# A change to a kernel

A Trainium2 kernel in raw Bass. Each change is traced through the code before it is run; then its result is given, and at the end why.

## The inputs

From the reference program:

~~~python
D_MODEL = 1024
BATCH = 1
SEQ = 4096
DEPTH = 1
HEAD_DIM = 64
SB_WIDTH = D_MODEL // 2
SB_HEADS = SB_WIDTH // HEAD_DIM
LRU_WIDTH = D_MODEL // 4
LRU_BLOCKS = LRU_WIDTH // HEAD_DIM
XA_WIDTH = D_MODEL // 4
XA_HEADS = XA_WIDTH // HEAD_DIM
D_MIX = SB_WIDTH + LRU_WIDTH + XA_WIDTH
N_MEM = 256
CONV_WIDTH = 4
LRU_C = 8.0
Q_BLOCK = 128
EPS = 1e-6
IN_SPLITS = (SB_WIDTH, SB_WIDTH, SB_WIDTH, SB_WIDTH, LRU_WIDTH, LRU_WIDTH, XA_WIDTH, XA_WIDTH)
D_IN = 4 * SB_WIDTH + 2 * LRU_WIDTH + 2 * XA_WIDTH
kernel_name = 'hymba_style_stickbreak_rglru_memxattn'
_drawn_inputs = setup_inputs
def setup_inputs(seed: int = 0) -> dict:
    key = jax.random.key(seed)
    ks = jax.random.split(key, 20)
    f32 = jnp.float32
    def gain(k, shape):
        return 1.0 + 0.02 * jax.random.normal(k, shape, f32)
    u = jax.random.uniform(ks[12], (DEPTH, LRU_WIDTH), f32, minval=0.9, maxval=0.999)
    a0 = u ** (1.0 / LRU_C)
    return {
        'x': jax.random.normal(ks[0], (BATCH, SEQ, D_MODEL), f32),
        'mem': jax.random.normal(ks[1], (BATCH, N_MEM, D_MODEL), f32),
        'norm_g': gain(ks[2], (DEPTH, D_MODEL)),
        'w_in': jax.random.normal(ks[3], (DEPTH, D_MODEL, D_IN), f32) * D_MODEL ** -0.5,
        'sb_q_g': gain(ks[4], (DEPTH, HEAD_DIM)),
        'sb_k_g': gain(ks[5], (DEPTH, HEAD_DIM)),
        'conv_w': jax.random.normal(ks[6], (DEPTH, CONV_WIDTH, LRU_WIDTH), f32) * CONV_WIDTH ** -0.5,
        'conv_b': 0.01 * jax.random.normal(ks[7], (DEPTH, LRU_WIDTH), f32),
        'w_rg': jax.random.normal(ks[8], (DEPTH, LRU_BLOCKS, HEAD_DIM, HEAD_DIM), f32) * HEAD_DIM ** -0.5,
        'b_rg': 0.01 * jax.random.normal(ks[9], (DEPTH, LRU_WIDTH), f32),
        'w_ig': jax.random.normal(ks[10], (DEPTH, LRU_BLOCKS, HEAD_DIM, HEAD_DIM), f32) * HEAD_DIM ** -0.5,
        'b_ig': 0.01 * jax.random.normal(ks[11], (DEPTH, LRU_WIDTH), f32),
        'lru_lambda': jnp.log(a0) - jnp.log1p(-a0),
        'xa_q_g': gain(ks[13], (DEPTH, HEAD_DIM)),
        'xa_k_g': gain(ks[14], (DEPTH, HEAD_DIM)),
        'mem_g': gain(ks[15], (DEPTH, D_MODEL)),
        'w_mem_kv': jax.random.normal(ks[16], (DEPTH, D_MODEL, 2 * XA_WIDTH), f32) * D_MODEL ** -0.5,
        'w_out': jax.random.normal(ks[17], (DEPTH, D_MIX, D_MODEL), f32) * D_MIX ** -0.5,
    }
def setup_inputs(seed=0):
    import zlib
    import numpy as np
    out = dict(_drawn_inputs(seed))
    spreads = {}
    factors = {'norm_g': 5.681,
     'sb_q_g': 8.0,
     'sb_k_g': 8.0,
     'conv_b': 12.635,
     'b_rg': 64.0,
     'b_ig': 64.0,
     'xa_q_g': 8.0,
     'xa_k_g': 8.0,
     'mem_g': 8.0}
    for name, (base, spread) in spreads.items():
        noise = np.random.default_rng([zlib.crc32(name.encode()), seed]).standard_normal(out[name].shape)
        drawn = base * np.exp(spread * noise) if base else spread * noise
        out[name] = __import__('jax').numpy.asarray(drawn.astype(out[name].dtype))
    for name, factor in factors.items():
        out[name] = (out[name] * factor).astype(out[name].dtype)
    return out
~~~

## The kernel

This version passes the check below. Parts that the changes do not touch are left out, as marked.

~~~python
from contextlib import ExitStack
import numpy as np
import concourse.bass as bass
from concourse import mybir
F32 = mybir.dt.float32
F16 = mybir.dt.float16
BF16 = mybir.dt.bfloat16
I32 = mybir.dt.int32
U32 = mybir.dt.uint32
ALU = mybir.AluOpType
ACT = mybir.ActivationFunctionType
AX = mybir.AxisListType
RMAX = bass.bass_isa.ReduceOp.max
P = 128
# ... lines 15 to 21 left out
def hybrid_layer(nc, x, mem, norm_g, w_in, sb_q_g, sb_k_g, conv_w, conv_b, w_rg, b_rg, w_ig, b_ig,
                 lru_lambda, xa_q_g, xa_k_g, mem_g, w_mem_kv, w_out, out):
    S, D = x.shape[1], x.shape[2]
    NT = S // P
    KD = D // P
    GC = 512
    HD = sb_q_g.shape[1]
    HS = D // 2 // HD
    HX = D // 4 // HD
    NM = mem.shape[1]
    MT = NM // P
    LW = conv_w.shape[2]
# ... lines 34 to 40 stand in the diff
    ORDER = [G_Q, G_K, G_XA, G_LRU, G_SG, G_V]
    OC = D // GC
# ... lines 43 to 49 left out
    k_kept = nc.dram_tensor("k_kept", (NT, P, HS // 2, P), F32, kind="Internal").ap()
    v_kept = nc.dram_tensor("v_kept", (NT, P, 2, GC), F16, kind="Internal").ap()
    gate_kept = nc.dram_tensor("gate_kept", (NT, P, GC), F32, kind="Internal").ap()
    carry_kept = nc.dram_tensor("carry_kept", (NT, P, HS), F32, kind="Internal").ap()
    ctx = ExitStack()
    with ctx:
        def sb(name, shape, dt=F32):
            return ctx.enter_context(nc.sbuf_tensor(name, shape, dt))
        def sem(name):
# ... lines 59 to 68 stand in the diff
        x_res = sb("x_res", [P, D])
        y_hi = sb("y_hi", [P, KD, P], F16)
        y_lo = sb("y_lo", [P, KD, P], F16)
        q_raw = sb("q_raw", [P, HS, HD])
        k_raw = sb("k_raw", [P, HS, HD])
# ... lines 74 to 80 stand in the diff
        turned = sb("turned", [P, 2, 2 * HB, P], F16)
        turned_f32 = turned[:, :, :, :].rearrange("p a c t -> p (a c t)").bitcast(F32).rearrange("p (c t) -> p c t", t=P)
        squares = turned[:, 0, :, :].rearrange("p c t -> p (c t)").bitcast(F32)
# ... lines 84 to 93 left out
        ident = sb("ident", [P, P])
        restart = sb("restart", [P, HB * SEG], BF16)
# ... lines 96 to 99 left out
        gk = sb("gk", [P, 1])
# ... lines 101 to 119 left out
        ss_m = sb("ss_m", [P, MT * HX])
        rs_m = sb("rs_m", [P, MT * HX])
# ... lines 122 to 127 stand in the diff
        go_on = sb("go_on", [P, 1], I32)
        mx = sb("mx", [P, HX])
        neg_mx = sb("neg_mx", [P, HX])
# ... lines 131 to 147 left out
        bank = [ctx.enter_context(nc.psum_tensor(f"bank{i}", [P, GC], F32)) for i in range(8)]
        PROJ = bank[0:2]
        SCORE = bank[2:4]
# ... lines 151 to 158 stand in the diff
            mixed den_done rden_done gx_done y_mixed y_steps y_scaled turned_y y_hi_done y_lo_done
            x_sq x_rs_mid x_rs x_scaled turned_x x_hi_done x_lo_done out0_read out_ready left_done
            halo""".split()
# ... lines 162 to 164 left out
        x_loaded = sem("x_loaded")
# ... lines 166 to 171 stand in the diff
        kv_loaded = sem("kv_loaded")
# ... lines 173 to 186 left out
        fail_ones = sem("fail_ones")
# ... lines 188 to 201 left out
        def have(eng, signal, tile, each=1, short=0, ahead_of_loop=False):
            if not isinstance(tile, int) or tile >= 0:
                eng.wait_ge(signal, each * (tile + 1) - short)
                if ahead_of_loop or (not isinstance(tile, int) and eng.engine.name in alone):
                    eng.sem_inc(passed, 1)
        def have_dma(eng, signal, tile):
            have(eng, signal, tile, 16)
# ... lines 209 to 212 left out
        def steps(eng, body):
            for n in (-1, 0, 1):
                body(n, n % 2)
            with eng.Fori(1, NT // 2 - 1) as pair:
                body(2 * pair, 0)
# ... lines 218 to 224 stand in the diff
        far_kv = sem("far_kv")
        far_loaded = sem("far_loaded")
        far_stored = sem("far_stored")
# ... lines 228 to 240 stand in the diff
        consts = [0]
        block = ctx.enter_context(nc.Block())
        @block.sync
        def _(sp):
            def load_chunk(c):
                st = STAGE[c]
                before = [b for b in range(c) if STAGE[b] == st]
                if before:
                    sp.wait_ge(w_lo, before[-1] + 1)
                src = w_in_g[ORDER[c]] if c < 6 else w_out_g[c - 6]
                sp.dma_start(stage[st], src).then_inc(stage_loaded[st], 16)
            sp.dma_start(xy[:, :], x_t[0]).then_inc(x_loaded, 16)
# ... lines 253 to 257 left out
            sp.dma_start(mem_raw, mem_v).then_inc(mem_loaded, 16)
            sp.dma_start(mem_gain, mem_g[0:1, :].to_broadcast([P, D])).then_inc(mem_loaded, 16)
            sp.dma_start(kv_raw, w_kv_v).then_inc(kv_loaded, 16)
# ... lines 261 to 269 left out
            for dst, src in loads:
                sp.dma_start(dst, src, allow_slow_non_contiguous=True).then_inc(const_loaded, 16)
            sp.wait_ge(zeroed, 1)
            for dst, src in ((rg_blocks, w_rg), (ig_blocks, w_ig)):
                for b in range(LW // HD):
                    r = (b % 2) * HD
                    sp.dma_start(dst[r:r + HD, b // 2, r:r + HD], src[0, b]).then_inc(const_loaded, 16)
            n_const = 16 * (len(loads) + 2 * (LW // HD))
            consts[0] = n_const
            def keep(name, dst, src, tile, ready):
                for signal in ready:
                    have(sp, signal, tile)
                sp.dma_start(dst[tile], src).then_inc(kept[name], 16)
            def body(n, p):
                X, A, B, C = stages(n)
                q = 1 - p
                if C:
                    sp.dma_start(x_res[:, :], x_t[n - 2]).then_inc(res_loaded, 16)
                if B:
# ... lines 289 to 297 stand in the diff
                    sp.dma_start(xy[:, :], x_t[n + 1]).then_inc(x_loaded, 16)
                if isinstance(n, int) and n == 0:
                    for c in range(3, CH):
                        load_chunk(c)
                if A:
                    have_dma(sp, kept["gate"], n - 1)
# ... lines 304 to 309 stand in the diff
                    have_dma(sp, stored, n - 2)
            steps(sp, body)
            def row(i, w, before, n_steps):
                for dst, src in ((q_t[:, :, :], q_kept[i]), (gate[:, 0, 0:GC], gate_kept[i]),
# ... lines 314 to 321 stand in the diff
                sp.dma_start(out_t[i], x_res[:, :]).then_inc(far_stored, 16)
                have(sp, far_stored, w, 16)
            rest(sp, row)
        @block.gpsimd
        def _(pool):
            pool.memset(ident[:, :], 0.0).then_inc(ident_zero, 1)
            pool.memset(rg_blocks[:, :, :], 0.0)
# ... lines 329 to 336 stand in the diff
            pool.memset(restart[:, :].rearrange("p (h s) -> p h s", s=SEG)[:, :, HW:SEG], 1.0)
            pool.affine_select(out=ident[:, :], in_=ident[:, :], compare_op=ALU.not_equal, fill=1.0, base=0,
                               pattern=[[-1, P]], channel_multiplier=1).then_inc(const_made, 1)
            def chunk_max(c):
                pool.wait_ge(w_top, c + 1)
# ... lines 342 to 356 left out
            def body(n, p):
                X, A, B, C = stages(n)
                first = isinstance(n, int) and n == 0
                if first:
# ... lines 361 to 363 left out
                        chunk_max(c)
# ... lines 365 to 378 stand in the diff
                    pool.tensor_scalar(rs[:, :], ss[:, :], 1.0 / HD, EPS, ALU.mult, ALU.add).then_inc(s["rs_mid"], 1)
                    have(pool, s["rs_mid"], n)
                    pool.tensor_tensor(rs[:, :], rs[:, :], mhalf_c[:, :].to_broadcast([P, 20]), ALU.pow
# ... lines 382 to 392 left out
                if X:
# ... lines 394 to 397 left out
                    have(pool, s["x_rs_mid"], n + 1)
# ... lines 399 to 404 stand in the diff
            pool.partition_all_reduce(left_all[:, :], left_max[:, :], P, RMAX).then_inc(left_top_all, 1)
        @block.scalar
        def _(act):
# ... lines 408 to 413 left out
            def lru_exp():
                act.wait_ge(lam_abs, 1)
                act.activation(tiny[:, 1, :], tiny[:, 0, :], ACT.Exp, scale=-1.0).then_inc(lam_exp, 1)
            def memory_values(m):
                at = slice(m * HX * HD, (m + 1) * HX * HD)
# ... lines 419 to 421 left out
                act.activation(mk_squares[:, at], SCORE[m][:, 0:HX * HD], ACT.Square).then_inc(m_kv_sq, 1)
            def chunk_high(c):
                act.wait_ge(w_factor, c + 1)
                if c < 6:
# ... lines 426 to 428 left out
                    for k in range(KD):
                        last = act.activation(w_pair[:, g, 0, k, :], stage[STAGE[c]][:, k, :], ACT.Copy,
                                              scale=g_scaled[:, c % 2, k:k + 1])
# ... lines 432 to 435 left out
            def turned_high(signal):
                for b in range(2):
                    last = act.activation(turned[:, 0, 4 * b:4 * b + 4, :], TURN[b][:, :].rearrange("p (c t) -> p c t", t=P),
                                          ACT.Copy, scale=WTOP)
                last.then_inc(signal, 1)
            def body(n, p):
                X, A, B, C = stages(n)
# ... lines 443 to 447 left out
                    chunk_high(1)
# ... lines 449 to 456 stand in the diff
                    act.activation(q_raw[:, :, :], PROJ[0][:, :].rearrange("p (h d) -> p h d", d=HD), ACT.Copy,
                                   scale=unscale[:, G_Q:G_Q + 1])
                    act.activation(squares, PROJ[0][:, :], ACT.Square, scale=unscale[:, G_Q:G_Q + 1]
# ... lines 460 to 477 stand in the diff
                    act.activation(k_raw[:, :, :], PROJ[1][:, :].rearrange("p (h d) -> p h d", d=HD), ACT.Copy,
                                   scale=unscale[:, G_K:G_K + 1])
                    act.activation(squares, PROJ[1][:, :], ACT.Square, scale=unscale[:, G_K:G_K + 1]
                                   ).then_inc(s["k_read"], 1)
                if first:
                    chunk_high(3)
                    for m in range(MT):
# ... lines 485 to 492 stand in the diff
                    have(act, s["y_mixed"], n - 2)
                    u = unscale[:, G_XA:G_XA + 1]
                    act.activation(xq_raw[:, :, :], PROJ[0][:, 0:HX * HD].rearrange("p (h d) -> p h d", d=HD), ACT.Copy,
                                   scale=u)
# ... lines 497 to 501 left out
                if B:
                    have(act, s["gates_done"], n - 1)
                    have(act, s["h_done"], n - 2)
                    for g, (dst, bias) in enumerate(((rec_g, brg), (in_g, big))):
                        for h in range(LH):
                            at = (g * LH + h) * P
# ... lines 508 to 515 left out
                if B:
# ... lines 517 to 519 left out
                    for h in range(LH):
                        act.activation(tanh_l[:, h, :], rec_g[:, h, :], ACT.Tanh, scale=rate[:, h:h + 1])
# ... lines 522 to 528 stand in the diff
                                              bias=neg_mx[:, h:h + 1], scale=ZSCALE, accum_out=den[:, h:h + 1])
                    last.then_inc(s["p_done"], 1)
# ... lines 531 to 535 left out
                if A:
                    have(act, proj_done[3], n)
                    u = unscale[:, G_LRU:G_LRU + 1]
                    act.activation(lx_raw[:, :], PROJ[1][:, 0:LW], ACT.Copy, scale=u)
                    act.activation(gate[:, p, D // 2:D // 2 + LW], PROJ[1][:, LW:GC], ACT.Sigmoid, scale=u
# ... lines 541 to 554 stand in the diff
                    have(act, proj_done[4], n)
# ... lines 556 to 566 stand in the diff
                    have(act, s["turned_p"], n - 1)
                    act.activation(turned_f32[:, 0:4, :], TURN[0][:, :].rearrange("p (c t) -> p c t", t=P), ACT.Copy
# ... lines 569 to 578 left out
            def row(i, w, before, n_steps):
                with act.Fori(0, n_steps) as j:
                    u = before + j
                    have(act, far["scored"], u)
                    for odd in range(2):
                        z = SCORE[odd][:, :].rearrange("p (h s) -> p h s", s=P)
                        act.activation(fail[:, odd::2, 0:P], z, ACT.Sigmoid, scale=-ZSCALE)
                        last = act.activation(take[:, odd::2, 0:P], z, ACT.Sigmoid, scale=ZSCALE)
                    last.then_inc(far["sigmoids"], 1)
                    have(act, far["turned"], u)
                    turned_high(far["t_act"])
                    have(act, far["summed"], u)
                have(act, far_row["turned_y"], w)
                act.activation(y_hi[:, 0:4, :], TURN[0][:, :].rearrange("p (c t) -> p c t", t=P), ACT.Copy
                               ).then_inc(far_row["hi"], 1)
            rest(act, row)
        @block.vector
        def _(dve):
# ... lines 597 to 678 left out
            def memory_keys():
                for m in range(MT):
                    dve.wait_ge(m_kv_sq, m + 1)
                    at = slice(m * HX * HD, (m + 1) * HX * HD)
                    dve.tensor_reduce(ss_m[:, m * HX:(m + 1) * HX], mk_squares[:, at].rearrange("p (h d) -> p h d", d=HD),
                                      AX.X, ALU.add).then_inc(m_kv_sum, 1)
            def memory_keys_norm():
                dve.wait_ge(m_rs, 2)
                heads = mk_raw.rearrange("p (h d) -> p h d", d=HD)
# ... lines 688 to 696 left out
            def turned_low(signal):
                for b in range(2):
                    last = dve.scalar_tensor_tensor(turned[:, 1, 4 * b:4 * b + 4, :],
                                                    TURN[b][:, :].rearrange("p (c t) -> p c t", t=P), WTOP,
                                                    turned[:, 0, 4 * b:4 * b + 4, :], ALU.mult, ALU.subtract)
                last.then_inc(signal, 1)
            def body(n, p):
                X, A, B, C = stages(n)
# ... lines 705 to 714 left out
                if B:
                    have(dve, s["turned_qk"], n - 1)
                    have_dma(dve, kept["q"], n - 2)
                    dve.tensor_scalar(q_t[:, :, :], TURN[0][:, :].rearrange("p (c t) -> p c t", t=P), gq[:, :], None,
                                      ALU.mult).then_inc(s["q_evac"], 1)
# ... lines 720 to 723 left out
                    dve.tensor_copy(conv_in[:, :, TAPS - 1:], SMALL[:, 2 * P:4 * P].rearrange("p (h t) -> p h t", t=P)
                                    ).then_inc(s["xqc_evac"], 1)
# ... lines 726 to 737 left out
                def head_sums(signal, done, at, heads):
                    have(dve, signal, n)
# ... lines 740 to 757 stand in the diff
                                             ALU.mult, ALU.mult).then_inc(done, 1)
                if A:
                    head_sums(s["q_read"], s["q_sum"], 0, HS)
                if first:
# ... lines 762 to 769 stand in the diff
                    next_chunk(3)
                    memory_keys()
                    lru_start()
# ... lines 773 to 783 stand in the diff
                    head_sums(s["xa_read"], s["xq_sum"], 2 * HS, HX)
                    silu(s["xa_read"], s["gate_x"], PROJ[0][:, HX * HD:GC], slice(D - HX * HD, D), G_XA)
# ... lines 786 to 788 left out
                if B:
# ... lines 790 to 795 left out
                    dve.tensor_scalar(neg_mx[:, :], mx[:, :], -ZSCALE, None, ALU.mult).then_inc(s["neg_done"], 1)
# ... lines 797 to 810 left out
                if B:
# ... lines 812 to 816 left out
                    flat = "p h t -> p (h t)"
                    dve.scalar_tensor_tensor(beta[:, :, :].rearrange(flat), tanh_l[:, :, :].rearrange(flat), -2.0,
                                             beta[:, :, :].rearrange(flat), ALU.mult, ALU.mult).then_inc(s["beta_steps"], 1)
# ... lines 820 to 823 left out
                if first:
                    chunk_factor(6)
                    chunk_low(6)
# ... lines 827 to 834 stand in the diff
                    have(dve, s["u_done"], n - 1)
                    for h in range(LH):
# ... lines 837 to 844 stand in the diff
                    if isinstance(n, int) and n < 0:
# ... lines 846 to 904 left out
            dve.wait_ge(s["left_done"], NT)
            dve.tensor_reduce(left_max[:, :], left[:, :], AX.X, ALU.max).then_inc(left_top, 1)
            dve.wait_ge(left_top_all, 1)
# ... lines 908 to 918 stand in the diff
                        last = dve.tensor_tensor_scan(flat, flat, restart[:, 0:P], carry[:, 0, h:h + 1], ALU.mult, ALU.max)
                    last.then_inc(far["scanned"], 1)
                    have(dve, far["ends"], u)
                    have(dve, far["scanned"], u)
                    dve.tensor_copy(carry[:, 0, :], fail[:, :, 0])
                    dve.tensor_tensor(take[:, :, 0:P], take[:, :, 0:P], fail[:, :, 1:P + 1], ALU.mult
                                      ).then_inc(far["weights"], 1)
# ... lines 926 to 928 left out
                    dve.tensor_tensor(xy[:, 0:GC], xy[:, 0:GC], HEADS[:, :], ALU.add).then_inc(far["added"], 1)
# ... lines 930 to 933 left out
                dve.tensor_reduce(y_max[:, :], xy[:, 0:GC], AX.X, ALU.max, apply_absolute_value=True).then_inc(far_row["steps"], 1)
# ... lines 935 to 943 left out
                dve.tensor_scalar(xy[:, 0:GC], xy[:, 0:GC], y_inv[:, :], TOP, ALU.mult, ALU.mult).then_inc(far_row["scaled"], 1)
                have(dve, far_row["hi"], w)
                dve.tensor_tensor(y_lo[:, 0:4, :], TURN[0][:, :].rearrange("p (k t) -> p k t", t=P), y_hi[:, 0:4, :],
                                  ALU.subtract).then_inc(far_row["lo"], 1)
                have(dve, far_row["products"], w)
                for c in range(OC):
# ... lines 950 to 955 stand in the diff
            pe.wait_ge(const_made, 1)
# ... lines 957 to 985 left out
            def body(n, p):
                X, A, B, C = stages(n)
# ... lines 988 to 1002 left out
                if B:
# ... lines 1004 to 1014 left out
                    for c in range(LH):
# ... lines 1016 to 1043 stand in the diff
                    for h in range(HX):
                        r = slice((h % 2) * HD, (h % 2 + 1) * HD)
# ... lines 1046 to 1049 left out
                    for g, blocks in enumerate((rg_blocks, ig_blocks)):
                        for h in range(LH):
                            at = (g * LH + h) * P
# ... lines 1053 to 1066 left out
                def turn_weights(src, signal):
                    for i in range(8):
# ... lines 1069 to 1104 stand in the diff
                    have(pe, s["y_hi_done"], n - 2)
# ... lines 1106 to 1133 left out
            def row(i, w, before, n_steps):
                have(pe, far_loaded, w, 64, ahead_of_loop=True)
                with pe.Fori(0, n_steps) as j:
                    u = before + j
                    have(pe, far_kv, u, 32)
                    for h in range(HS):
                        r = slice((h % 2) * HD, (h % 2 + 1) * HD)
                        last = pe.matmul(SCORE[h % 2][:, (h // 2) * P:(h // 2 + 1) * P], q_t[r, h // 2, :],
                                         k_t[r, 0, h // 2, :], start=True, stop=True)
                    last.then_inc(far["scored"], 1)
                    have(pe, far["weights"], u)
                    for h in range(HS):
                        last = pe.transpose(TURN[h // 4][:, (h % 4) * P:(h % 4 + 1) * P], take[:, h, 0:P], ident[:, :])
                    last.then_inc(far["turned"], 1)
                    have(pe, far["t_act"], u)
                    have(pe, far["t_dve"], u)
                    for h in range(HS):
                        cols = slice(h * HD, (h + 1) * HD)
                        pe.matmul(HEADS[:, cols], turned[:, 0, h, :], v_sb[:, 0, 0, cols], start=True, stop=False)
                        pe.matmul(HEADS[:, cols], turned[:, 0, h, :], v_sb[:, 0, 1, cols], start=False, stop=False)
                        last = pe.matmul(HEADS[:, cols], turned[:, 1, h, :], v_sb[:, 0, 0, cols], start=False, stop=True)
                    last.then_inc(far["summed"], 1)
                    have(pe, far["added"], u)
                have(pe, far_row["scaled"], w)
                for k in range(4):
                    last = pe.transpose(TURN[0][:, k * P:(k + 1) * P], xy[:, k * P:(k + 1) * P], ident[:, :])
                last.then_inc(far_row["turned_y"], 1)
                have(pe, far_row["lo"], w)
                for c in range(OC):
                    for k in range(4):
                        pe.matmul(PROJ[c][:, :], y_hi[:, k, :], wo_pair[:, c, 0, k, :], start=k == 0, stop=False)
                        pe.matmul(PROJ[c][:, :], y_hi[:, k, :], wo_pair[:, c, 1, k, :], start=False, stop=False)
                        last = pe.matmul(PROJ[c][:, :], y_lo[:, k, :], wo_pair[:, c, 0, k, :], start=False, stop=k == 3)
                last.then_inc(far_row["products"], 1)
                have(pe, far_row["result"], w)
# ... lines 1169 to 1185 left out
~~~

## The check

Each version is built for the chip and then run in the instruction-level simulator with its race detector on. The run must end, and the outputs must be finite and agree with the reference within bounds. A version can fail by a data race, a semaphore race, a deadlock, NaN or inf, wrong values, a read of memory that it has not written, or a refusal by the build. The simulator fills memory that was never written with NaN and refuses most reads of bytes that still belong to an earlier tile.

## Change 1, to the kernel above

~~~diff
--- before.py
+++ after.py
@@ -34,7 +34,8 @@
     LH = LW // P
     TAPS = conv_w.shape[1]
     ZSCALE = HD ** -0.5
-    HW = 2 * P
+    HALF = P // 2
+    HW = P
     SEG = HW + 1
     HB = HS // 2
     G_Q, G_K, G_V, G_SG, G_LRU, G_XA = range(6)
@@ -59,10 +60,13 @@
             return ctx.enter_context(nc.semaphore(name))
         w_pair = sb("w_pair", [P, 6, 2, KD, GC], F16)
         wo_pair = sb("wo_pair", [P, OC, 2, KD, GC], F16)
-        fail_g = sb("fail_and_take", [P, HS * SEG + HS * HW])
+        fail_g = sb("fail_and_take", [P, HS * SEG + HS * HW + HX * NM + 2 * GC])
         fail = fail_g[:, 0:HS * SEG].rearrange("p (h s) -> p h s", s=SEG)
         take = fail_g[:, HS * SEG:HS * SEG + HS * HW].rearrange("p (h s) -> p h s", s=HW)
-        probs = fail[:, 0:HX, 0:NM]
+        at = HS * SEG + HS * HW
+        probs = fail_g[:, at:at + HX * NM].rearrange("p (h m) -> p h m", m=NM)
+        at += HX * NM
+        v_back = fail_g[:, at:at + 2 * GC].bitcast(F16).rearrange("p (b a n) -> p b a n", b=2, a=2)
         xy = sb("xy", [P, D])
         x_hi = sb("x_hi", [P, KD, P], F16)
         x_lo = sb("x_lo", [P, KD, P], F16)
@@ -74,7 +78,7 @@
         xq_raw = sb("xq_raw", [P, HX, HD])
         lx_raw = sb("lx_raw", [P, LW])
         v_sb = sb("v_sb", [P, 2, 2, GC], F16)
-        k_t = sb("k_t", [P, 2, HS // 2, P])
+        k_t = sb("k_t", [P, 2, HS // 2, HALF + P])
         q_t = sb("q_t", [P, HS // 2, P])
         xq_t = sb("xq_t", [P, HX // 2, P])
         gate = sb("gate", [P, 2, D])
@@ -122,6 +126,8 @@
         ss_x = sb("ss_x", [P, 1])
         rs_x = sb("rs_x", [P, 1])
         carry = sb("carry", [P, 2, HS])
+        done_keys = sb("done_keys", [P, 1])
+        new_keys = sb("new_keys", [P, 1])
         left = sb("left", [P, HS])
         left_max = sb("left_max", [P, 1])
         left_all = sb("left_all", [P, 1])
@@ -151,8 +157,7 @@
         TURN = bank[4:6]
         SMALL = bank[6]
         HEADS = bank[7]
-        names = """turned_qk q_evac k_evac xqc_evac scores0 scores1 sig0 sig1 masked0 masked1 scan0 scan1
-            w0 w1 turned_w0 turned_w1 w0_act w0_dve w1_act w1_dve heads0 heads1
+        names = """turned_qk q_evac k_evac xqc_evac scores sig masked scan w turned_w w_act w_dve heads
             q_read k_read xa_read lru_read sg_read v_hi v_read q_sum k_sum xq_sum rs_mid rs_done normed
             gate_x gate_l gate_sb xa_scores mx_done neg_done p_done turned_p p_act p_dve
             conv gates_done gates_read tanh_done beta_steps ui_done beta_done u_done h_done
@@ -166,6 +171,8 @@
         res_loaded = sem("res_loaded")
         stored = sem("stored")
         kept = {k: sem(k + "_kept") for k in ("q", "k", "v", "gate", "carry")}
+        v_back_old = sem("v_back_old")
+        v_back_new = sem("v_back_new")
         const_loaded = sem("const_loaded")
         gain_loaded = sem("gain_loaded")
         mem_loaded = sem("mem_loaded")
@@ -218,7 +225,7 @@
                 body(2 * pair + 1, 1)
             for n in range(NT - 2, NT + 2):
                 body(n, n % 2)
-        step_names = "scored sigmoids ends scanned weights turned t_act t_dve summed added".split()
+        step_names = "scored sigmoids cut ends scanned weights turned t_act t_dve summed added fresh".split()
         far = {n: sem("far_" + n) for n in step_names}
         row_names = "zero gated steps scaled turned_y hi lo products result".split()
         far_row = {n: sem("far_row_" + n) for n in row_names}
@@ -228,13 +235,15 @@
         left_top = sem("left_top")
         left_top_all = sem("left_top_all")
         go_on_set = sem("go_on_set")
+        keys_set = sem("keys_set")
         def rest(eng, row):
             eng.wait_ge(go_on_set, 1)
             flag = eng.value_load(go_on[0:1, 0:1])
             with eng.If(flag > 0):
                 with eng.Fori(0, NT // 2 - 1) as r:
-                    row(r + 2, 2 * r, (NT - 1) * r, r + 1)
-                    row(NT - 1 - r, 2 * r + 1, (NT - 1) * r + r + 1, NT - 2 - r)
+                    row(r + 1, 2 * r, NT * r, r + 1)
+                    row(NT - 1 - r, 2 * r + 1, NT * r + r + 1, NT - 1 - r)
+                row(NT // 2, NT - 2, NT * (NT // 2 - 1), NT // 2)
             eng.end_ifs()
         CH = 6 + OC
         STAGE = [0, 1, 2, 0, 1, 2, 1, 2]
@@ -289,9 +298,9 @@
                     have_dma(sp, kept["q"], n - 2)
                     have_dma(sp, kept["k"], n - 2)
                     keep("q", q_kept, q_t[:, :, :], n - 1, [s["q_evac"]])
-                    keep("k", k_kept, k_t[:, q, :, :], n - 1, [s["k_evac"]])
+                    keep("k", k_kept, k_t[:, q, :, HALF:], n - 1, [s["k_evac"]])
                     have_dma(sp, kept["carry"], n - 2)
-                    keep("carry", carry_kept, carry[:, q, :], n - 1, [s["w1"]])
+                    keep("carry", carry_kept, carry[:, q, :], n - 1, [s["w"]])
                 if X and not (isinstance(n, int) and n < 0):
                     have(sp, s["turned_y"], n - 2)
                     have(sp, s["turned_x"], n)
@@ -304,6 +313,13 @@
                     have_dma(sp, kept["v"], n - 1)
                     keep("gate", gate_kept, gate[:, p, 0:GC], n, [s["gate_sb"]])
                     keep("v", v_kept, v_sb[:, p, :, :], n, [s["v_read"]])
+                    if isinstance(n, int) and n == 0:
+                        sp.wait_ge(fail_ones, 1)
+                    have(sp, s["heads"], n - 1)
+                    have_dma(sp, v_back_old, n - 1)
+                    have_dma(sp, v_back_new, n - 1)
+                    sp.dma_start(v_back[HALF:P, p, :, :], v_sb[0:HALF, p, :, :]).then_inc(v_back_old, 16)
+                    sp.dma_start(v_back[0:HALF, q, :, :], v_sb[HALF:P, p, :, :]).then_inc(v_back_new, 16)
                 if C:
                     have(sp, s["out_ready"], n - 2)
                     sp.dma_start(out_t[n - 2], x_res[:, :]).then_inc(stored, 16)
@@ -314,8 +330,8 @@
                                  (carry[:, 0, :], carry_kept[i]), (x_res[:, :], out_t[i])):
                     sp.dma_start(dst, src).then_inc(far_loaded, 16)
                 with sp.Fori(0, n_steps) as j:
-                    key = nc.s_assert_within(i - 2 - j, 0, NT - 3)
-                    sp.dma_start(k_t[:, 0, :, :], k_kept[key]).then_inc(far_kv, 16)
+                    key = nc.s_assert_within(i - 1 - j, 0, NT - 2)
+                    sp.dma_start(k_t[:, 0, :, HALF:], k_kept[key]).then_inc(far_kv, 16)
                     sp.dma_start(v_sb[:, 0, :, :], v_kept[key]).then_inc(far_kv, 16)
                     have(sp, far["summed"], before + j)
                 have(sp, far_row["result"], w)
@@ -329,8 +345,7 @@
             pool.memset(ig_blocks[:, :, :], 0.0).then_inc(zeroed, 1)
             pool.memset(mhalf_c[:, :], -0.5)
             pool.memset(restart[:, :], 0.0)
-            pool.memset(k_t[:, 1, :, :], 0.0)
-            pool.memset(v_sb[:, 1, :, :], 0.0)
+            pool.memset(k_t[:, 0, :, 0:HALF], 0.0)
             pool.memset(h_sb[:, :, :], 0.0)
             pool.memset(conv_in[:, :, :], 0.0).then_inc(zeroed, 1)
             pool.wait_ge(zeroed, 2)
@@ -365,14 +380,13 @@
                     memory_heads()
                     chunk_max(5)
                 if B:
-                    for half in range(2):
-                        have(pool, s[f"sig{half}"], n - 1)
-                        hs = slice(half * HB, half * HB + HB)
-                        pool.affine_select(out=fail[:, hs, P:HW], in_=fail[:, hs, P:HW], compare_op=ALU.is_gt, fill=1.0,
-                                           base=0, pattern=[[0, HB], [-1, P]], channel_multiplier=1)
-                        pool.affine_select(out=take[:, hs, P:HW], in_=take[:, hs, P:HW], compare_op=ALU.is_gt, fill=0.0,
-                                           base=0, pattern=[[0, HB], [-1, P]], channel_multiplier=1
-                                           ).then_inc(s[f"masked{half}"], 1)
+                    have(pool, s["sig"], n - 1)
+                    for fill, area in ((1.0, fail), (0.0, take)):
+                        for top in (0, HALF):
+                            own = area[top:top + HALF, :, HALF:HW]
+                            last = pool.affine_select(out=own, in_=own, compare_op=ALU.is_gt, fill=fill, base=0,
+                                                      pattern=[[0, HS], [-1, HALF]], channel_multiplier=1)
+                    last.then_inc(s["masked"], 1)
                 if A:
                     have(pool, s["xq_sum"], n)
                     have(pool, s["normed"], n - 1)
@@ -399,6 +413,7 @@
                     pool.tensor_tensor(rs_x[:, :], rs_x[:, :], mhalf_c[:, :], ALU.pow).then_inc(s["x_rs"], 1)
                 if first:
                     pool.wait_ge(w_lo, CH)
+                    pool.memset(v_back[0:HALF, 0, :, :], 0.0)
                     pool.memset(fail[:, :, HW:SEG], 1.0).then_inc(fail_ones, 1)
             steps(pool, body)
             pool.wait_ge(left_top, 1)
@@ -449,8 +464,9 @@
                 if B:
                     have(act, s["turned_qk"], n - 1)
                     have_dma(act, kept["k"], n - 2)
-                    act.activation(k_t[:, q, :, :], TURN[1][:, :].rearrange("p (c t) -> p c t", t=P), ACT.Copy,
-                                   scale=gk[:, :]).then_inc(s["k_evac"], 1)
+                    keys = TURN[1][:, :].rearrange("p (c t) -> p c t", t=P)
+                    act.activation(k_t[:, p, :, 0:HALF], keys[:, :, HALF:P], ACT.Copy, scale=gk[:, :])
+                    act.activation(k_t[:, q, :, HALF:], keys, ACT.Copy, scale=gk[:, :]).then_inc(s["k_evac"], 1)
                 if A:
                     have(act, proj_done[0], n)
                     have(act, s["x_sq"], n)
@@ -460,18 +476,15 @@
                                    ).then_inc(s["q_read"], 1)
                 if first:
                     chunk_high(2)
-                def sigmoids(half):
-                    have(act, s[f"scores{half}"], n - 1)
-                    for odd in range(2):
-                        hs = slice(half * HB + odd, half * HB + HB, 2)
-                        z = SCORE[odd][:, :].rearrange("p (h s) -> p h s", s=HW)
-                        act.activation(fail[:, hs, 0:HW], z, ACT.Sigmoid, scale=-ZSCALE)
-                        last = act.activation(take[:, hs, :], z, ACT.Sigmoid, scale=ZSCALE)
-                    last.then_inc(s[f"sig{half}"], 1)
                 if B:
                     if isinstance(n, int) and n == 1:
                         act.wait_ge(fail_ones, 1)
-                    sigmoids(0)
+                    have(act, s["scores"], n - 1)
+                    for odd in range(2):
+                        z = SCORE[odd][:, :].rearrange("p (h s) -> p h s", s=HW)
+                        act.activation(fail[:, odd::2, 0:HW], z, ACT.Sigmoid, scale=-ZSCALE)
+                        last = act.activation(take[:, odd::2, :], z, ACT.Sigmoid, scale=ZSCALE)
+                    last.then_inc(s["sig"], 1)
                 if A:
                     have(act, proj_done[1], n)
                     have(act, s["q_sum"], n)
@@ -485,8 +498,6 @@
                         memory_values(m)
                     lru_exp()
                     chunk_high(4)
-                if B:
-                    sigmoids(1)
                 if A:
                     have(act, proj_done[2], n)
                     have(act, s["k_sum"], n)
@@ -522,7 +533,6 @@
                         last = act.activation(decay[:, h, :], rec_g[:, h, :], ACT.Exp, scale=rate[:, h:h + 1])
                     last.then_inc(s["tanh_done"], 1)
                     have(act, s["neg_done"], n - 1)
-                    have(act, s["w0"], n - 1)
                     have(act, s["rden_done"], n - 2)
                     for h in range(HX):
                         last = act.activation(probs[:, h, :], SCORE[h % 2][:, (h // 2) * NM:(h // 2 + 1) * NM], ACT.Exp,
@@ -541,14 +551,12 @@
                                    ).then_inc(s["lru_read"], 1)
                 if first:
                     chunk_high(6)
-                def weights_high(turned_done, evac_done):
-                    have(act, turned_done, n - 1)
+                if B:
+                    have(act, s["turned_w"], n - 1)
                     have(act, s["xq_sum"], n if A else n - 1)
                     if X:
                         have(act, s["x_sq"], n + 1)
-                    turned_high(evac_done)
-                if B:
-                    weights_high(s["turned_w0"], s["w0_act"])
+                    turned_high(s["w_act"])
                     have(act, s["beta_steps"], n - 1, 3)
                     act.activation(beta[:, :, :], beta[:, :, :], ACT.Sqrt).then_inc(s["beta_done"], 1)
                 if A:
@@ -556,11 +564,12 @@
                     have_dma(act, kept["gate"], n - 1)
                     act.activation(gate[:, p, 0:GC], PROJ[0][:, :], ACT.Sigmoid, scale=unscale[:, G_SG:G_SG + 1]
                                    ).then_inc(s["sg_read"], 1)
-                if B:
-                    weights_high(s["turned_w1"], s["w1_act"])
                 if A:
                     have(act, proj_done[5], n)
-                    have(act, s["heads1"], n - 1)
+                    have(act, s["heads"], n - 1)
+                    if not isinstance(n, int) or n:
+                        have_dma(act, v_back_old, n - 2)
+                        have_dma(act, v_back_new, n - 2)
                     have_dma(act, kept["v"], n - 1)
                     act.activation(v_sb[:, p, 0, :], PROJ[1][:, :], ACT.Copy, scale=VDOWN).then_inc(s["v_hi"], 1)
                 if B:
@@ -740,18 +749,17 @@
                     dve.tensor_reduce(ss[:, at:at + heads],
                                       squares[:, 0:heads * HD].rearrange("p (h d) -> p h d", d=HD), AX.X, ALU.add
                                       ).then_inc(done, 1)
-                def stick(half):
-                    have(dve, s[f"masked{half}"], n - 1)
-                    flat = fail_g[:, half * HB * SEG:(half + 1) * HB * SEG][:, ::-1]
-                    dve.tensor_tensor_scan(flat, flat, restart[:, ::-1], 1.0, ALU.mult, ALU.max
-                                           ).then_inc(s[f"scan{half}"], 1)
-                    have(dve, s[f"scan{half}"], n - 1)
-                    hs = slice(half * HB, half * HB + HB)
-                    if half == 0:
-                        have_dma(dve, kept["carry"], n - 2)
-                    dve.tensor_copy(carry[:, q, hs], fail[:, hs, 0])
-                    dve.tensor_tensor(take[:, hs, :], take[:, hs, :], fail[:, hs, 1:SEG], ALU.mult
-                                      ).then_inc(s[f"w{half}"], 1)
+                def stick():
+                    have(dve, s["masked"], n - 1)
+                    for half in range(2):
+                        flat = fail_g[:, half * HB * SEG:(half + 1) * HB * SEG][:, ::-1]
+                        last = dve.tensor_tensor_scan(flat, flat, restart[:, ::-1], 1.0, ALU.mult, ALU.max)
+                    last.then_inc(s["scan"], 1)
+                    have(dve, s["scan"], n - 1)
+                    have_dma(dve, kept["carry"], n - 2)
+                    dve.tensor_copy(carry[:, q, :], fail[:, :, 0])
+                    dve.tensor_tensor(take[:, :, :], take[:, :, :], fail[:, :, 1:SEG], ALU.mult
+                                      ).then_inc(s["w"], 1)
                 def silu(signal, done, src, cols, group):
                     have(dve, signal, n)
                     dve.scalar_tensor_tensor(gate[:, p, cols], src, unscale[:, group:group + 1], gate[:, p, cols],
@@ -762,8 +770,6 @@
                     next_chunk(2)
                     for m in range(MT):
                         memory_turned(m)
-                if B:
-                    stick(0)
                 if A:
                     head_sums(s["k_read"], s["k_sum"], HS, HS)
                 if first:
@@ -773,11 +779,11 @@
                     next_chunk(4)
                     chunk_factor(5)
                 if B:
-                    stick(1)
+                    stick()
                     if isinstance(n, int) and n == 1:
                         dve.memset(left[:, :], 0.0).then_inc(s["left_done"], 1)
                     else:
-                        have(dve, s["w1"], n - 1)
+                        have(dve, s["w"], n - 1)
                         have(dve, s["left_done"], n - 2)
                         dve.tensor_tensor(left[:, :], left[:, :], carry[:, q, :], ALU.max).then_inc(s["left_done"], 1)
                 if A:
@@ -827,8 +833,8 @@
                     chunk_top(7)
                     memory_keys_turned()
                 if B:
-                    have(dve, s["w0_act"], n - 1)
-                    turned_low(s["w0_dve"])
+                    have(dve, s["w_act"], n - 1)
+                    turned_low(s["w_dve"])
                 if A:
                     silu(s["sg_read"], s["gate_sb"], PROJ[0][:, :], slice(0, GC), G_SG)
                 if B:
@@ -837,8 +843,6 @@
                         last = dve.tensor_tensor_scan(h_sb[:, h, :], decay[:, h, :], in_g[:, h, :],
                                                       h_sb[:, h, P - 1:P], ALU.mult, ALU.add)
                     last.then_inc(s["h_done"], 1)
-                    have(dve, s["w1_act"], n - 1)
-                    turned_low(s["w1_dve"])
                 if X:
                     have(dve, s["x_rs"], n + 1)
                     dve.tensor_scalar(xy[:, :], xy[:, :], rs_x[:, :], None, ALU.mult).then_inc(s["x_scaled"], 1)
@@ -908,11 +912,21 @@
             dve.tensor_scalar(go_on[:, :], left_all[:, :], 0.0, None, ALU.is_gt).then_inc(go_on_set, 1)
             def row(i, w, before, n_steps):
                 have(dve, far_loaded, w, 64)
+                dve.memset(done_keys[0:HALF, :], 1.0)
+                dve.memset(new_keys[0:HALF, :], 0.0)
                 dve.memset(xy[:, 0:GC], 0.0).then_inc(far_row["zero"], 1)
                 have(dve, far_row["zero"], w, ahead_of_loop=True)
                 with dve.Fori(0, n_steps) as j:
                     u = before + j
                     have(dve, far["sigmoids"], u)
+                    near = fail[:, :, HALF:P]
+                    dve.tensor_scalar(near, near, done_keys[:, :], None, ALU.max)
+                    near = take[:, :, HALF:P]
+                    dve.tensor_scalar(near, near, new_keys[:, :], None, ALU.mult).then_inc(far["cut"], 1)
+                    have(dve, far["cut"], u)
+                    dve.memset(done_keys[0:HALF, :], 0.0)
+                    dve.memset(new_keys[0:HALF, :], 1.0).then_inc(far["fresh"], 1)
+                    have(dve, far["fresh"], u)
                     dve.tensor_copy(fail[:, :, P], carry[:, 0, :]).then_inc(far["ends"], 1)
                     for h in range(HS):
                         flat = fail[:, h, 0:P][:, ::-1]
@@ -950,6 +964,9 @@
                     part = x_res[:, c * GC:(c + 1) * GC]
                     last = dve.scalar_tensor_tensor(part, PROJ[c][:, :], y_un[:, 0, c:c + 1], part, ALU.mult, ALU.add)
                 last.then_inc(far_row["result"], 1)
+            dve.memset(done_keys[:, :], 0.0)
+            dve.memset(new_keys[:, :], 1.0).then_inc(keys_set, 1)
+            dve.wait_ge(keys_set, 1)
             rest(dve, row)
         @block.tensor
         def _(pe):
@@ -1016,28 +1033,24 @@
                         pe_last = pe.transpose(SMALL[:, (2 + c) * P:(3 + c) * P], lx_raw[:, c * P:(c + 1) * P], ident[:, :])
                     pe_last.then_inc(s["turned_qk"], 1)
                 project(0, [(s["gate_sb"], n - 1)])
-                def scores(half):
-                    for h in range(half * HB, half * HB + HB):
-                        r = slice((h % 2) * HD, (h % 2 + 1) * HD)
-                        at = ((h // 2) % 2) * HW
-                        z = SCORE[h % 2]
-                        pe.matmul(z[:, at:at + P], q_t[r, h // 2, :], k_t[r, p, h // 2, :], start=True, stop=True)
-                        last = pe.matmul(z[:, at + P:at + HW], q_t[r, h // 2, :], k_t[r, q, h // 2, :], start=True, stop=True)
-                    last.then_inc(s[f"scores{half}"], 1)
                 if B:
                     have(pe, s["q_evac"], n - 1)
                     have(pe, s["k_evac"], n - 1)
                     have(pe, s["p_done"], n - 2)
-                    scores(0)
+                    for c in range(HS // 2):
+                        for top in (0, HALF):
+                            for odd in range(2):
+                                r = slice(odd * HD, (odd + 1) * HD)
+                                last = pe.matmul(SCORE[odd][top:top + HALF, c * HW:(c + 1) * HW],
+                                                 q_t[r, c, top:top + HALF], k_t[r, q, c, top:top + HW],
+                                                 start=True, stop=True)
+                    last.then_inc(s["scores"], 1)
                 project(1, [(s["v_read"], n - 1)])
-                if B:
-                    have(pe, s["sig0"], n - 1)
-                    scores(1)
                 if static and n == 0:
                     memory_product()
                 project(2, [(s["q_read"], n)])
                 if B:
-                    have(pe, s["sig1"], n - 1)
+                    have(pe, s["sig"], n - 1)
                     have(pe, s["xqc_evac"], n - 1)
                     if static and n == 1:
                         pe.wait_ge(m_done, 1)
@@ -1069,36 +1082,31 @@
                         last = pe.transpose(TURN[i // 4][:, (i % 4) * P:(i % 4 + 1) * P],
                                             src[:, i // 2, (i % 2) * P:(i % 2 + 1) * P], ident[:, :])
                     last.then_inc(signal, 1)
-                def weigh(half_heads, signal):
-                    for i in range(4):
-                        cols = slice((half_heads * 4 + i) * HD, (half_heads * 4 + i + 1) * HD)
-                        for own in range(2):
-                            hi, lo = turned[:, 0, 2 * i + own, :], turned[:, 1, 2 * i + own, :]
-                            v = v_sb[:, q if own else p, :, cols]
-                            pe.matmul(HEADS[:, cols], hi, v[:, 0, :], start=own == 0, stop=False)
-                            pe.matmul(HEADS[:, cols], hi, v[:, 1, :], start=False, stop=False)
-                            last = pe.matmul(HEADS[:, cols], lo, v[:, 0, :], start=False, stop=own == 1)
-                    last.then_inc(signal, 1)
-                if B:
-                    have(pe, s["w0"], n - 1)
+                if B:
+                    have(pe, s["w"], n - 1)
                     if C:
                         have(pe, s["y_lo_done"], n - 2)
-                    turn_weights(take[:, 0:4, :], s["turned_w0"])
+                    for h in range(HS):
+                        last = pe.transpose(TURN[h // 4][:, (h % 4) * P:(h % 4 + 1) * P], take[:, h, :], ident[:, :])
+                    last.then_inc(s["turned_w"], 1)
                 project(4, [(s["gate_x"], n)])
                 if static and n == 0:
                     memory_keys_turn()
                 if B:
-                    have(pe, s["w0_act"], n - 1)
-                    have(pe, s["w0_dve"], n - 1)
+                    have(pe, s["w_act"], n - 1)
+                    have(pe, s["w_dve"], n - 1)
                     have(pe, s["v_read"], n - 1)
-                    weigh(0, s["heads0"])
-                    have(pe, s["w1"], n - 1)
-                    turn_weights(take[:, 4:8, :], s["turned_w1"])
+                    have_dma(pe, v_back_old, n - 1)
+                    have_dma(pe, v_back_new, n - 2)
+                    for h in range(HS):
+                        cols = slice(h * HD, (h + 1) * HD)
+                        for hi_lo, part in ((0, 0), (0, 1), (1, 0)):
+                            for top, v in ((0, v_back), (HALF, v_sb)):
+                                last = pe.matmul(HEADS[top:top + HALF, cols], turned[:, hi_lo, h, top:top + HALF],
+                                                 v[:, q, part, cols], start=hi_lo + part == 0, stop=hi_lo == 1)
+                    last.then_inc(s["heads"], 1)
                 project(5, [(s["gate_l"], n)])
                 if B:
-                    have(pe, s["w1_act"], n - 1)
-                    have(pe, s["w1_dve"], n - 1)
-                    weigh(1, s["heads1"])
                     have(pe, s["p_done"], n - 1)
                     turn_weights(probs, s["turned_p"])
                 if C:
~~~

### Trace

1. Diff, hunk by hunk.
 - `HW` 256→128, so `SEG` 129; `HALF` = 64.
 - `fail_g` gains `probs` and `v_back` areas; `k_t` widens to 192 columns.
 - New `done_keys`, `new_keys`; half-wise signals merged into `scores sig masked scan w turned_w w_act w_dve heads`.
 - New `v_back_old`, `v_back_new`, `cut`, `fresh`, `keys_set`; `rest` now covers rows 1..NT-1.
 - SP keeps `k_t[..., HALF:]`, adds two SBUF-to-SBUF DMAs, and far keys start at i-1.
 - Pool: other memsets, four `affine_select`s, a `v_back` memset.
 - ACT: two key copies, one sigmoid group, no `w0` wait before `probs`, new waits before `v_hi`.
 - DVE: one `stick`, one `turned_low`, far cut.
 - PE: scores and heads split by query half.

2. Sizes. Old `fail_g` is 8·257 + 8·256 = 4104 words. New is 1032 + 1024 + 1024 + 1024 = 4104, the same. `v_back` is 1024 words = 2048 fp16 = 2·2·512. `k_t` grows 2048 bytes; `restart` goes 2056→1032 bytes; the two key flags add 8. Net growth is 1032 bytes. Several allocations are left out, so no total can be formed.

3. Which keys does a query see? With `top=0`, `k_t[r, q, c, 0:128]` is the previous tile's last 64 keys and the own first 64. With `top=64`, `64:192` is the own 128. Tile n-1 sits in slot q; ACT also writes its last 64 keys into slot p, where tile n looks. Values match: `v_back[0:64, q]` holds the previous tile's second half, `v_back[64:128]` the own first half, and `v_sb` all own keys. The orders agree row by row.

4. Mask. The own diagonal lies in columns 64..127 for both halves, and p - j > 0 keeps strictly earlier keys. For `top=64` this requires the channel count to start at the operand's first partition. The Trainium skill does not say how `affine_select` counts; the printed code has no line against it. This stays a small doubt.

5. Tile 0. Pool zeroes `k_t[:, 0, :, 0:HALF]` and `v_back[0:HALF, 0]`. The absent keys give take 0.5 times value 0, hence nothing. The carry of tile 0 is kept out of `left` by the memset at n=1, and no far row has i=0. `k_t[:,1]` and `v_sb[:,1]` lose their memsets, but slot 1 is first read for tile 1, after ACT and DVE write it.

6. Could the `v_back` area still be staging when it is written? Its aliases are left out, but Pool waits `w_lo` ≥ CH before the memset, then increments `fail_ones`. SP waits for `fail_ones` at n=0 before the first DMA, and ACT waits for it at n=1 before `probs`. PE at n=1 waits for `v_back_old` = 16, which follows `fail_ones`, so the memset is covered although `v_back_new` is skipped for tile -1.

7. Does that SP wait deadlock at n=0? All chunks 3..7 and x tile 1 are issued before it. ACT skips its new waits at n=0, so the weight chain reaches `w_lo` = 8. It ends.

8. `v_back` middle trip, n=6, p=0. SP writes `[64:128, 0]` (tile 6) and `[0:64, 1]` (for tile 7). Last readers are heads of tiles 4 and 5; `have(sp, s["heads"], n - 1)` waits for 6, which closes both. PE heads of tile 5 wait for old ≥ 96 and new ≥ 80, exactly the copies of tiles 5 and 4. SP already waited for `v_read` of tile 6, so sources are complete and the heads wait adds no cycle: PE issues heads n-1 before project(5).

9. Two DMAs on one semaphore could mix counts, since the Trainium skill's DMA page warns that in-flight DMAs sharing one semaphore satisfy a wait early. SP waits for `v_back_old` and `v_back_new` of n-1 before issuing n, so only one is in flight on each. ACT's wait for n-2 before overwriting `v_sb[:, p]` covers both copies that read that slot.

10. Key copy WAR. At body n ACT writes `k_t[:, p, :, 0:HALF]`, last read by scores of tile n-2. ACT waits for `turned_qk` n-1, issued by PE after those scores, and matmuls complete in program order. The kept-key DMA reads only `HALF:`. The area `HALF:` of slot q is guarded by `kept["k"]` n-2.

11. PSUM. Scores: each bank holds 4·128 = 512 columns; row tile `odd` always writes bank SCORE[odd], so different row tiles never share a bank, and no group accumulates. Heads: the halves accumulate interleaved in HEADS partitions 0..63 and 64..127. The Trainium skill's PSUM page states clearing works per bank × quadrant, so `start` of one half leaves the other's bits. Each head's six matmuls end before the next head's start.

12. Removed waits. `probs` no longer overlaps `fail`, so the `w0` wait is unneeded. `take` is rewritten after ACT has itself waited for `turned_w` of the earlier tile, which also implies `w` and its carry copy. `carry` waits for kept n-2. TURN is reused by `probs` only after `w_act` and `w_dve` waits in PE order.

13. Engine order: scores → `sig` → Pool `masked` → DVE `stick` → `w` → PE `turned_w` → `w_act` → `w_dve` → heads → `v_hi`. project(1) follows scores without awaiting `sig`; project(2) needs only `q_read`, issued before the sigmoids. DVE `k_sum` before `stick` needs `k_read`, which follows. No cycle appears.

14. Far rows, NT=32. r=0 gives i=1 with 1 step, before 0, and i=31 with 31 steps, before 1; the pair sums to 32. r=14 gives 15 and 17. The last row is 16, w=30, before 480, 16 steps. Keys run i-1..0, maximum 30. In the first step the lower 64 queries have columns 64..127 forced to fail 1 and take 0, since already counted; the others keep theirs. `cut` orders flag reads before the memset, `fresh` orders it before the next use, `zero` covers the row start, `keys_set` the initial flags. The sentinel column `fail[:, :, P]` is index 128 of 129, legal.

15. Weighing. No printed line leaves a fault. The riskiest access is the `v_back` ping-pong, closed by the `heads` wait in SP and the two DMA waits in PE. Residual doubts are the channel count of the half-partition mask, left-out aliases of `k_t`, and space. The forecast is a pass.

Verdict before the run: it passes the check (chance of passing: 80 in 100).

### Result

The version was refused by the build.

~~~text
AssertionError: matmul output free dimension mismatch: expected 192 (rhs free dimension), but got 128
  line 971, in hybrid_layer: @block.tensor
  line 1177, in _: rest(pe, row)
  line 244, in rest: row(r + 1, 2 * r, NT * r, r + 1)
  line 1149, in row: last = pe.matmul(SCORE[h % 2][:, (h // 2) * P:(h // 2 + 1) * P], q_t[r, h // 2, :],
~~~

## Trying a fix

The message stops at the PE matmul of `row`, reached from the first `row` call in `rest`. The output slice `SCORE[h % 2][:, (h // 2) * P:(h // 2 + 1) * P]` has P = 128 columns. The rhs `k_t[r, 0, h // 2, :]` takes the whole last dimension, which the change widened from `P` to `HALF + P` = 64 + 128 = 192. These are the got 128 and the expected 192. SP was adapted: it loads each far tile into `k_t[:, 0, :, HALF:]`, so the 128 kept keys lie in columns 64 to 191. The matmul must read that range; `0:P` would have the right width but the wrong keys. Widening the output would score stale keys and overflow the bank. The other printed uses of `k_t` name their range or meet a matching one.

~~~diff
--- before.py
+++ after.py
@@ -1148,5 +1148,5 @@
                         r = slice((h % 2) * HD, (h % 2 + 1) * HD)
                         last = pe.matmul(SCORE[h % 2][:, (h // 2) * P:(h // 2 + 1) * P], q_t[r, h // 2, :],
-                                         k_t[r, 0, h // 2, :], start=True, stop=True)
+                                         k_t[r, 0, h // 2, HALF:], start=True, stop=True)
                     last.then_inc(far["scored"], 1)
                     have(pe, far["weights"], u)
~~~

The slice `HALF:` gives 192 - 64 = 128 columns, equal to the output, and exactly the columns that SP fills before `far_kv` reaches its count. No wait, signal or allocation changes. The refusal came while the PE block was built, so nothing has run in the simulator yet: the query-half matmuls, the `v_back` copies and the far cut could still hide a race or a wrong value. Their printed waits and orders hold, so a pass is likely. Chance of passing: 80 in 100.

The patched version failed with a data race.

~~~text
RaceCondition: Serialization hazard (Pool instruction with Q7 core 0 reading SBUF partitions 64-79 then Pool instruction with Q7 core 4 reading SBUF partitions 64-79): the earlier instruction is Pool instruction #355 and engine Pool is only synchronized with Pool instructions through #351 when the current instruction issues; two Q7 cores both reading, or both writing, the same 16 SBUF partitions at the same time can corrupt data and hang the Pool engine (seen on trn2 hardware). Make the Pool engine wait for the earlier instruction's completion before it issues the current one.
Earlier instruction:
[cut]
~~~

### A second try, on top of the first

The first fault is gone: the build passed, and a race that it hid now shows. The selects of the change on `area[top:top + HALF, :, HALF:HW]` with `top` = 64 are Pool instructions whose core 0 reads partitions 64-79, because cores count from the operand's start. The next Pool instruction over all 128 partitions, likely `pool.tensor_scalar(rs[:, :], ss[:, :], ...)`, serves 64-79 with core 4. Pool is known complete only through #351 there, while the earlier instruction is #355; its listing is cut. Waiting for `xq_sum` and `normed` does not cover the selects. This repair supplies completion of the upper-half selects after them, and also waits for all earlier Pool work before them. One full-partition select cannot express both diagonals, so the half operands stay.

~~~diff
--- before.py
+++ after.py
@@ -158,5 +158,5 @@
         SMALL = bank[6]
         HEADS = bank[7]
-        names = """turned_qk q_evac k_evac xqc_evac scores sig masked scan w turned_w w_act w_dve heads
+        names = """turned_qk q_evac k_evac xqc_evac scores sig masked_low masked scan w turned_w w_act w_dve heads
             q_read k_read xa_read lru_read sg_read v_hi v_read q_sum k_sum xq_sum rs_mid rs_done normed
             gate_x gate_l gate_sb xa_scores mx_done neg_done p_done turned_p p_act p_dve
@@ -382,10 +382,11 @@
                 if B:
                     have(pool, s["sig"], n - 1)
-                    for fill, area in ((1.0, fail), (0.0, take)):
-                        for top in (0, HALF):
+                    for top, signal in ((0, s["masked_low"]), (HALF, s["masked"])):
+                        for fill, area in ((1.0, fail), (0.0, take)):
                             own = area[top:top + HALF, :, HALF:HW]
                             last = pool.affine_select(out=own, in_=own, compare_op=ALU.is_gt, fill=fill, base=0,
                                                       pattern=[[0, HS], [-1, HALF]], channel_multiplier=1)
-                    last.then_inc(s["masked"], 1)
+                        last.then_inc(signal, 1)
+                        have(pool, signal, n - 1)
                 if A:
                     have(pool, s["xq_sum"], n)
~~~

The lower selects now end with `masked_low`, and Pool waits for it before core 0 touches partition 64; that closes earlier full-width work too. Waiting for `masked` then separates the upper selects from everything after. Both signals come from Pool work already issued, so no cycle arises, and each counts one per tile. One semaphore is added, where the change had removed several. A race or wrong value further on could still have been hidden, above all around `v_back` or the far rows. Chance of passing: 77 in 100.

The patched version passed the check.

The run confirms the patches together in the check; the patched version was not run on a chip. They cure both faults, the race by two Pool waits that give up overlap between its instructions. The message shows only the need for the wait on `masked`; the one on `masked_low` was not tested alone. The first forecast's "Their printed waits and orders hold" left out the Pool selects. The second try's "Waiting for `xq_sum` and `normed` does not cover the selects" was false: DVE increments `xq_sum` of tile n only after `stick` has waited for `masked` of tile n-1, so `pool.tensor_scalar(rs[:, :], ...)` already came after the selects. The pair in the message therefore likely stands in a body with `B` and without `A`, where that wait is absent; its later instruction is not printed.

## Why change 1 failed

The first fault is decided by the rule in the build's message, that a matmul's output and its rhs have equal free dimensions. Before the change the open slice was safe because `k_t` ended in `P`.

The second fault has its own rule. A Pool compute instruction hands out its partitions to the Q7 cores in groups of 16, counted from the operand's start partition. Two Pool instructions whose operands start at different partitions can therefore serve the same group with different cores, and issuing them in order on one queue does not keep those cores apart. The Trainium skill's GPSIMD Engine Reference says that consecutive Pool instructions are no barrier between Q7 cores. Where both read, or both write, such a group, a wait that covers the earlier instruction's completion, directly or through another engine, or an explicit drain is needed even where the two touch different tensors.

Before the change both selects of a half of the heads covered all 128 partitions, so there each core kept its own 16. The cut by query half brought in the start at partition 64.

On a chip. The build refuses this version, so no program exists and nothing reaches a chip.

The trace in hindsight. Step 14 checked the far rows' counts, key indices and cut flags, but not the tensor queue's far loop. Step 1 had noted that `k_t` widens, and steps 3 and 10 followed only the readers and writers inside `body`. The diff pointed to the omission: the sync queue's far load was changed to `HALF:`, while the matmul that reads that load has no hunk.

Step 4 came close to the second fault. It saw that the mask starts at partition 64 and asked only where the channel count begins. The patched version's agreement with the reference bears out the count that it required. It did not ask which Q7 core serves partition 64 in that select and in the next Pool instruction over all partitions. Step 13 followed `masked` to DVE and did not ask what orders Pool's own later work after the selects. With `A` the wait for `xq_sum` does, through DVE; without `A` no wait printed in `body` does.

Step 15's "No printed line leaves a fault" is therefore false, and its doubts name neither the far matmul's shape nor the order of Pool against Pool. Steps 6, 8 and 9 on `v_back` hold, and so do the row counts in step 14.

To carry over. When a change widens a buffer's dimension, find every use of that buffer on every queue, including lines the diff does not touch, and recompute each open slice `:` against its partner operand's shape. When a change gives a Pool operand a new start partition, work out which Q7 core serves each 16 partitions before and after it, and look for a completion wait wherever the core differs.
